# A change to a kernel

A Trainium2 kernel in Tile. Each change is traced through the code before it is run; then its result is given, and at the end why.

## The inputs

From the reference program:

~~~python
D_MODEL = 1024
BATCH = 1
SEQ = 1024
DEPTH = 1
DEC_BATCH = 8
DEC_SEQ = 1
PAST_LEN = 8192
PAGE_SIZE = 128
MIX_WIDTH = D_MODEL
POOL_WIDTH = MIX_WIDTH // 2
POOL_WINDOWS = (2, 4, 8, 16)
POOL_GROUPS = len(POOL_WINDOWS)
POOL_GROUP_WIDTH = POOL_WIDTH // POOL_GROUPS
POOL_BUF = max(POOL_WINDOWS) - 1
GLA_WIDTH = MIX_WIDTH - POOL_WIDTH
GLA_HEADS = 4
GLA_DV = GLA_WIDTH // GLA_HEADS
GLA_DK = GLA_DV // 2
GLA_KEY_WIDTH = GLA_HEADS * GLA_DK
GLA_GATE_RANK = 16
GLA_GATE_NORM = 16.0
GLA_CHUNK = 64
MEM_TOKENS = 256
MEM_HEADS = 4
MEM_HEAD_DIM = D_MODEL // MEM_HEADS
D_FF = 4 * D_MODEL
EPS = 1e-6
SPLITS = (POOL_WIDTH, POOL_WIDTH + GLA_KEY_WIDTH, POOL_WIDTH + 2 * GLA_KEY_WIDTH,
          POOL_WIDTH + 2 * GLA_KEY_WIDTH + GLA_WIDTH, POOL_WIDTH + 2 * GLA_KEY_WIDTH + 2 * GLA_WIDTH)
IN_COLS = POOL_WIDTH + 2 * GLA_KEY_WIDTH + 2 * GLA_WIDTH + GLA_GATE_RANK
kernel_name = 'hybrid_pool_gla_memxattn_step'
~~~

The reference program's inputs, by name, type and shape:

~~~text
x_prompt: float32 [1, 1024, 1024]
x_sample: float32 [8, 1, 1024]
state_pool: float32 [1, 8, 15, 512]
state_gla: float32 [1, 8, 4, 64, 128]
cache_mem_k: float32 [1, 8, 256, 4, 256]
cache_mem_v: float32 [1, 8, 256, 4, 256]
mem_prompt: float32 [1, 256, 1024]
norm_mix_g: float32 [1, 1024]
w_in: float32 [1, 1024, 2064]
w_forget_up: float32 [1, 16, 256]
b_forget: float32 [1, 256]
w_pool: float32 [1, 4, 128, 128]
pool_scale: float32 [1, 512]
gla_norm_g: float32 [1, 4, 128]
w_out: float32 [1, 1024, 1024]
mem_norm_g: float32 [1, 1024]
w_km: float32 [1, 1024, 1024]
w_vm: float32 [1, 1024, 1024]
norm_mem_g: float32 [1, 1024]
w_qm: float32 [1, 1024, 1024]
w_om: float32 [1, 1024, 1024]
norm_ffn_g: float32 [1, 1024]
w_up: float32 [1, 1024, 4096]
w_down: float32 [1, 4096, 1024]
norm_final_g: float32 [1024]
~~~

## The kernel

This version passes the check below. Parts that the changes do not touch are left out, as marked.

~~~python
from contextlib import ExitStack
import concourse.bass as bass
import concourse.tile as tile
from concourse import mybir
from concourse.masks import make_identity
from concourse._compat import with_exitstack
F32 = mybir.dt.float32
F32R = mybir.dt.float32r
AF = mybir.ActivationFunctionType
ALU = mybir.AluOpType
AX = mybir.AxisListType
PSUM = bass.MemoryType.PSUM
DRAM = bass.MemoryType.DRAM
P = 128
D = 1024
KC = D // P
TP = 1024
NB = 8
NT = TP + NB
# ... lines 20 to 27 left out
MT = 256
MC = MT // P
MH = 4
MD = 256
FF = 4096
FC = 4
FB = FF // (FC * P)
HA = 512
HB = NT - HA
EPS = 1e-6
LN_SHIFT = 44
LN2 = 0.6931471805599453
START_A = "m0 l1 m1 l0 x0 x1 x2"
START_B = "l2 K0 S q0 R x3 K1 x4 K2 l3 e0 t0 e1 l4 L q1 e2 t1"
START_C = ("q2 X0 X1 l5 K3 X2 X3 q4 f0 K4 K5 e3 e4 e5 l6 t2 X4 q3 f1 K6 t4 f2 N l7 K7 f3 f4 X5 e7 X6 f5 t3 t7 r f6 e6 "
           "t5 X7 t6 f7")
GLA = ("P0 m a0 P2 v b0 m n0 m P3 m m P1 o0 m a1 t0 a2 . b1 n1 . m b2 a3 . m n2 m s0 s1 . b3 o1 m ... t1 n3 m m . "
# ... lines 45 to 51 stand in the diff
@with_exitstack
def body(ctx, tc, a, o):
    nc = tc.nc
    V, A, G, PE, SY = nc.vector, nc.scalar, nc.gpsimd, nc.tensor, nc.sync
    const = ctx.enter_context(tc.tile_pool(name="const", bufs=1))
    S = ctx.enter_context(tc.tile_pool(name="S", bufs=19))
    dr = ctx.enter_context(tc.tile_pool(name="dr", bufs=1, space=DRAM))
    tmp = ctx.enter_context(tc.tile_pool(name="tmp", bufs=4))
    front = ctx.enter_context(ExitStack())
    sm = front.enter_context(tc.tile_pool(name="sm", bufs=2))
    wp = front.enter_context(tc.tile_pool(name="wp", bufs=2))
    front_p = ctx.enter_context(ExitStack())
    mp = front_p.enter_context(tc.tile_pool(name="mp", bufs=2, space=PSUM))
    accp = front_p.enter_context(tc.tile_pool(name="accp", bufs=2, space=PSUM))
    BANKS = NG
    def slot(shape, dt=F32, name="slot"):
        return S.tile(shape, dt, tag="s", name=name)
    def T(name, n=NT):
        return tmp.tile([P, n], F32, tag="t", name=name)
    def f(x):
        return x.bitcast(F32)
# ... lines 73 to 76 left out
    def gains(*names):
        rows = [a[nm][0] if nm == "gla_norm_g" else a[nm][0].rearrange("(c p) -> c p", p=P) for nm in names]
        n = sum(r.shape[0] for r in rows)
# ... lines 80 to 82 left out
        for nm, r in zip(names, rows):
            SY.dma_start(grow[i:i + r.shape[0]], r)
            gv[nm] = gcol[:, i:i + r.shape[0]]
            i += r.shape[0]
# ... lines 87 to 92 left out
    mem = slot([P, MC, D], F32, "mem")
    for c in range(MC):
        SY.dma_start(mem[:, c, :], a["mem_prompt"][0, c * P:(c + 1) * P, :])
# ... lines 96 to 103 left out
    G.affine_select(out=mask, in_=mask, compare_op=ALU.is_ge, fill=0.0, base=0, pattern=[[1, P]], channel_multiplier=-1)
    icnt = const.tile([P, 16], F32, name="icnt")
    G.iota(icnt, pattern=[[1, 16]], base=1, channel_multiplier=0, allow_small_or_imprecise_dtypes=True)
    V.reciprocal(out=icnt, in_=icnt)
    NR = NB * NBUF
    selw = const.tile([P, 4, NB], F32, name="selw")
    for gi, w in enumerate(POOL_W):
        V.memset(selw[:, gi, :], 1.0 / w)
        G.affine_select(out=selw[:, gi, :], in_=selw[:, gi, :], compare_op=ALU.is_ge, fill=0.0,
                        base=-(16 - w), pattern=[[-NBUF, NB]], channel_multiplier=1)
        G.affine_select(out=selw[:, gi, :], in_=selw[:, gi, :], compare_op=ALU.is_ge, fill=0.0,
# ... lines 115 to 117 left out
    for t, r in ((sel2, 0), (sel2b, NB)):
        V.memset(t, 1.0)
        G.affine_select(out=t, in_=t, compare_op=ALU.is_equal, fill=0.0, base=-r, pattern=[[-1, NB]],
                        channel_multiplier=1)
    V.tensor_tensor(out=sel2, in0=sel2, in1=sel2b, op=ALU.add)
    gains_turn()
    def split(dst_hi, dst_lo, src, scale=None, eng=None):
        if scale is None:
            A.copy(out=dst_hi, in_=src)
            (eng or V).tensor_tensor(out=dst_lo, in0=src, in1=f(dst_hi), op=ALU.subtract)
        else:
            A.activation(out=dst_hi, in_=src, func=AF.Copy, scale=scale)
            V.scalar_tensor_tensor(out=dst_lo, in0=src, scalar=scale, in1=f(dst_hi), op0=ALU.mult, op1=ALU.subtract)
    def two(t):
        return t[:, 0, :], t[:, 1, :]
    def load_w(src, name):
        n = src.shape[1]
        K = src.shape[0] // P
        sv = src.rearrange("(k p) c -> p k c", p=P)
        out = []
        for k in range(0, K, 4):
            raw = wp.tile([P, 4, n], F32, tag="raw", name=name, bufs=3)
            SY.dma_start(raw, sv[:, k:k + 4, :])
            hi = wp.tile([P, 4, n], F32R, tag="whi", name=name + "h", bufs=3)
            lo = wp.tile([P, 4, n], F32R, tag="wlo", name=name + "l", bufs=3)
            split(hi, lo, raw)
            out += [(hi[:, i, :], lo[:, i, :]) for i in range(4)]
        return out
    ALL = [(g * GS, g * GS + GS) for g in range(NG)]
    HALVES = [[(0, HA)], [(HA, HA + HB // 2), (HA + HB // 2, NT)]]
    def gemm_steps(src, X, name, cols=ALL):
        W = src if isinstance(src, list) else load_w(src, name)
        acc = accp.tile([P, BANKS, 512], F32, tag="acc", name="acc")
        yield acc[:, :len(cols), :cols[0][1] - cols[0][0]]
        for k in range(len(W)):
            hi, lo = W[k]
            for i, (w, j) in enumerate(((hi, 0), (hi, 1), (lo, 0))):
                for g, (c0, c1) in enumerate(cols):
                    PE.matmul(acc[:, g, :c1 - c0], w, X[k][j][:, c0:c1],
                              start=(k == 0 and i == 0), stop=(k == len(W) - 1 and i == 2))
            yield
    def gemm_chunk(src, X, name):
        it = gemm_steps(src, X, name)
        acc = next(it)
        for _ in it:
# ... lines 163 to 165 left out
    def begin(src, X, name, n, done, *args, cols=ALL):
        assert not going
        it = gemm_steps(src, X, name, cols)
        going.append((it, next(it), [n], done, args))
# ... lines 170 to 176 left out
    def rsqrt_(out, v, t):
        A.activation(out=t, in_=v, func=AF.Ln, scale=2.0 ** -LN_SHIFT)
        A.activation(out=out, in_=t, func=AF.Exp, scale=-0.5, bias=expb[:out.shape[0]])
        A.activation(out=t, in_=out, func=AF.Square)
        V.tensor_tensor(out=t, in0=t, in1=v, op=ALU.mult)
        A.activation(out=t, in_=t, func=AF.Copy, scale=-0.5, bias=1.5)
        V.tensor_tensor(out=out, in0=out, in1=t, op=ALU.mult)
# ... lines 184 to 196 left out
    def tokens_rsqrt():
        V.tensor_scalar(out=tn[:, 1, :], in0=tn[:, 0, :], scalar1=1.0 / D, scalar2=EPS, op0=ALU.mult, op1=ALU.add)
        rsqrt_(tn[:, 0, :], tn[:, 1, :], tn[:, 2, :])
    def tokens_sum(ss, name):
# ... lines 201 to 203 left out
        v, t = T("v"), T("vt")
        r = sm.tile([P, NT], F32, tag="rbc", name=name, bufs=1)
        V.tensor_scalar(out=g3(v), in0=pt[:, :, :GS], scalar1=1.0 / D, scalar2=EPS, op0=ALU.mult, op1=ALU.add)
        rsqrt_(r, v, t)
        rr.append(r)
    def tokens_spread(name):
        r = sm.tile([P, NT], F32, tag="rbc", name=name, bufs=1)
        spread(r, tn[:, 0, :], NT)
        rr.append(r)
    rr = []
    class SumSq:
        def __init__(self):
            self.ss = T("ss")
            self.n = 0
        def add(self, x):
            if self.n == 0:
                A.activation(out=self.ss, in_=x, func=AF.Square)
            else:
                sq = T("sq")
                A.activation(out=sq, in_=x, func=AF.Square)
                eng = V if self.n == KC - 1 else G
                eng.tensor_tensor(out=self.ss, in0=self.ss, in1=sq, op=ALU.add)
# ... lines 226 to 229 left out
    mv_d = dr.tile([P, MC, D], F32, name="mv_d")
    xd = dr.tile([KC, P, NT], F32, name="xd")
    mn = [slot([P, KC, MT], F32R, "mn%d" % j) for j in range(2)]
    mr = sm.tile([P, 3, MC], F32, tag="mr", name="mr", bufs=1)
    rm = sm.tile([P, MT], F32, tag="k1", name="rm")
    WK, H, FW, xt = {}, [], [], []
    def k_load(c):
        w = WK[c] = slot([P, 2, KC, P], F32R, "wk")
        src = a["w_km"][0][:, c * P:(c + 1) * P].rearrange("(k p) c -> p k c", p=P)
        for i in range(2):
            ks = slice(4 * i, 4 * i + 4)
            raw = wp.tile([P, 4, P], F32, tag="raw", name="wkm", bufs=3)
            SY.dma_start(raw, src[:, ks])
            split(w[:, 0, ks], w[:, 1, ks], raw, eng=(V, G)[i])
    def x_load(i):
        if i < 4:
            t = slot([P, 2, D], F32, "xt%d" % i)
            SY.dma_start(t, a["x_prompt"][0, i * 2 * P:(i + 1) * 2 * P, :].rearrange("(c p) d -> p c d", p=P))
        else:
            t = slot([NB, D], F32, "xs")
            SY.dma_start(t, a["x_sample"][:, 0, :])
        xt.append(t)
    def x_square(i):
        if i < 4:
            for j in range(2):
                A.activation(out=T("junk", D), in_=xt[i][:, j, :], func=AF.Square,
                             accum_out=tn[:, 0, 2 * i + j:2 * i + j + 1])
        else:
            A.activation(out=T("junk", D)[:NB], in_=xt[i], func=AF.Square, accum_out=tn[:NB, 0, NCH:])
    def mem_square():
        for c in range(MC):
            A.activation(out=T("junk", D), in_=mem[:, c, :], func=AF.Square, accum_out=mr[:, 0, c:c + 1])
        V.tensor_scalar(out=mr[:, 0, :], in0=mr[:, 0, :], scalar1=1.0 / D, scalar2=EPS, op0=ALU.mult, op1=ALU.add)
        rsqrt_(mr[:, 1, :], mr[:, 0, :], mr[:, 2, :])
    def mem_turn(c):
        for k in range(0, KC, 4):
# ... lines 266 to 269 left out
            mg = T("mg", 4 * P).rearrange("p (k n) -> p k n", k=4)
            V.tensor_tensor(out=mg, in0=pt, in1=gv["mem_norm_g"][:, k:k + 4].unsqueeze(2).broadcast_to([P, 4, P]),
                            op=ALU.mult)
            split(mn[0][:, k:k + 4, ms], mn[1][:, k:k + 4, ms], mg)
# ... lines 274 to 282 left out
        V.tensor_tensor(out=mkT[:, c, :], in0=WK.pop(c)[:, 0, :MT], in1=rm, op=ALU.mult)
# ... lines 284 to 288 left out
    def x_chunk(k):
        xT = T("xT")
# ... lines 291 to 294 left out
        V.tensor_copy(out=xT, in_=acc.rearrange("p g n -> p (g n)")[:, :NT])
        h = slot([P, 2, NT], F32R, "h%d" % k)
        split(h[:, 0, :], h[:, 1, :], xT, g_mix[:, k:k + 1])
        A.dma_start(xd[k], xT)
        H.append(two(h))
    def f_load():
        fraw = sm.tile([P, KC, 16], F32, tag="k05", name="fraw")
        with nc.allow_non_contiguous_dma(reason="16 columns"):
            SY.dma_start(fraw, w_in[:, 2048:2064].rearrange("(k p) c -> p k c", p=P))
        for k in range(0, KC, 4):
            t = sm.tile([P, 4, P], F32R, tag="k2", name="fw")
            V.memset(f(t), 0.0)
            split(t[:, :, 0:16], t[:, :, 16:32], fraw[:, k:k + 4, :])
            FW.extend(t[:, i, :] for i in range(4))
    def f_part(k):
        if k == 0:
            FW.append(accp.tile([P, BANKS, 512], F32, tag="acc", name="accf"))
# ... lines 312 to 343 left out
    V.tensor_tensor(out=g3(flow[:32]), in0=acc[:32, :, :GS], in1=g3(r1[:32]), op=ALU.mult)
    for i in range(2):
        SY.dma_start(wfu[16 * i:16 * i + 16], a["w_forget_up"][0])
    SY.dma_start(sp, a["state_pool"][0].rearrange("b j c -> (b j) c"))
    for b in range(NB):
        SY.dma_start(o["pool_s"][0, b, 0:NBUF - 1, :], sp[b * NBUF + 1:(b + 1) * NBUF, :])
    w_down = a["w_down"][0].rearrange("(j k p) c -> p j k c", j=2, p=P)
    UK = FF // (4 * P)
    wsd = {n: dr.tile([KC, P, UK, P], F32, name="wsd" + n) for n in "21"}
    def down_sums(u):
        m, k0 = u // 4, 4 * (u % 4)
        ws = slot([P, 3, 4, P], F32, "ws")
        for x, (i, j) in enumerate(((1, 0), (0, 0), (1, 1))):
            c0 = (i * KC // 2 + m) * P
            SY.dma_start(ws[:, x], w_down[:, j, k0:k0 + 4, c0:c0 + P])
        for x, n in enumerate("21"):
            V.tensor_tensor(out=ws[:, x], in0=ws[:, x], in1=ws[:, 2], op=ALU.add)
            SY.dma_start(wsd[n][u // 2][:, k0 % UK:k0 % UK + 4, :], ws[:, x])
# ... lines 362 to 366 left out
    Z = slot([P, 2, NT], F32, "Z")
    Y = slot([P, 2, NT], F32, "Y")
# ... lines 369 to 374 left out
    def forget():
        keep = T("keep", TP)
# ... lines 377 to 383 left out
        V.scalar_tensor_tensor(out=Y, in0=Z, scalar=-1.0, in1=Z, op0=ALU.mult, op1=ALU.max)
        A.activation(out=Y, in_=Y, func=AF.Exp, scale=-1.0)
        A.activation(out=Y, in_=Y, func=AF.Ln, bias=1.0)
        V.scalar_tensor_tensor(out=Z, in0=Z, scalar=0.0, in1=Y, op0=ALU.min, op1=ALU.subtract)
# ... lines 388 to 391 left out
        V.tensor_copy(out=ce, in_=zb[:, :, :, :, 63])
# ... lines 393 to 397 left out
        V.tensor_tensor(out=el, in0=em, in1=elm, op=ALU.mult)
# ... lines 399 to 401 left out
    PL = [slot([P, 2, NT], F32, "pl%d" % i) for i in range(2)]
    win_s = sm.tile([P, 4, NB], F32, tag="wins", name="win_s", bufs=1)
    ul = sm.tile([P, 4, NBUF + NB], F32, tag="ul", name="ul", bufs=1)
    def pool_in(gi):
        acc = win(UC + gi, "wu")
        U = T("U", PAD + NT)
        V.memset(U[:, :PAD], 0.0)
        V.tensor_tensor(out=g3(U[:, PAD:]), in0=acc, in1=g3(r1), op=ALU.mult)
        V.tensor_copy(out=ul[:, gi, :], in_=U[:, PAD + TP - NBUF:PAD + NT])
        return U
    def pool_win(gi, U):
        w = POOL_W[gi]
        s_, n, i = U, 1, 0
        ab = [T("W%d" % i, PAD + NT) for i in range(min(2, gi + 1))]
        while n < w:
            d_ = ab[i % 2]
            lo_ = 2 * n - 1
            G.tensor_tensor(out=d_[:, lo_:PAD + TP], in0=s_[:, lo_:PAD + TP], in1=s_[:, lo_ - n:PAD + TP - n], op=ALU.add)
            s_, n, i = d_, 2 * n, i + 1
        pl = PL[gi // 2][:, gi % 2, :]
        V.scalar_tensor_tensor(out=pl[:, w - 1:TP], in0=s_[:, PAD + w - 1:PAD + TP], scalar=1.0 / w,
                               in1=U[:, PAD + w - 1:PAD + TP], op0=ALU.mult, op1=ALU.subtract)
        V.tensor_tensor(out=pl[:, :w - 1], in0=s_[:, PAD:PAD + w - 1], in1=icnt[:, :w - 1], op=ALU.mult)
        V.tensor_tensor(out=pl[:, :w - 1], in0=pl[:, :w - 1], in1=U[:, PAD:PAD + w - 1], op=ALU.subtract)
        V.scalar_tensor_tensor(out=pl[:, TP:NT], in0=U[:, PAD + TP:PAD + NT], scalar=1.0 / w - 1.0, in1=win_s[:, gi, :],
                               op0=ALU.mult, op1=ALU.add)
    M = [None] * KC
    def pool_out(gi):
        ptp = mp.tile([P, 4, P], F32, tag="m", name="ptp")
        PE.transpose(ptp[:NBUF + NB, 0, :], ul[:, gi, :], ident)
        V.tensor_copy(out=pout[:, gi * P:(gi + 1) * P], in_=ptp[:NBUF + NB, 0, :])
        pr = slot([P, 2, NT], F32R, "pr")
        split(pr[:, 0, :], pr[:, 1, :], PL[gi // 2][:, gi % 2, :])
# ... lines 435 to 439 left out
        t = slot([P, 2, NT], F32R, "mp%d" % gi)
        split(g3(t[:, 0, :]), g3(t[:, 1, :]), acc[:, :, :GS], psc[:, gi:gi + 1])
# ... lines 442 to 446 left out
    def keys(p):
        if p == 0:
            kinv.append(slot([P, 2, TP], F32, "kinv"))
        acc = win(KCC + p, "wk")
        t = T("kt")
        V.tensor_tensor(out=g3(t), in0=acc, in1=g3(r1), op=ALU.mult)
        G.tensor_tensor(out=kinv[0][:, p, :], in0=t[:, :TP], in1=E2[:, p, :TP], op=ALU.mult)
        V.tensor_copy(out=ks[:, p, :], in_=t[:, TP:])
    def queries(p):
        if p == 0:
            qd.append(slot([P, 2, TP], F32, "qd"))
        acc = win(QC + p, "wq")
        t = T("qt")
        V.scalar_tensor_tensor(out=g3(t), in0=acc, scalar=DK ** -0.5, in1=g3(r1), op0=ALU.mult, op1=ALU.mult)
        G.tensor_tensor(out=qd[0][:, p, :], in0=t[:, :TP], in1=E1[:, p, :TP], op=ALU.mult)
# ... lines 462 to 465 left out
    def gates(h):
        if h % 2 == 0:
            gt.append(slot([P, 2, NT], F32, "gt%d" % (h // 2)))
        acc = win(GC + h, "wg")
        t = T("g")
        e = T("ge")
        V.tensor_tensor(out=g3(t), in0=acc, in1=g3(r1), op=ALU.mult)
        A.activation(out=e, in_=t, func=AF.Exp, scale=-1.0)
        A.activation(out=e, in_=e, func=AF.Copy, bias=1.0)
        V.reciprocal(out=e, in_=e)
        V.scalar_tensor_tensor(out=gt[h // 2][:, h % 2, :], in0=t, scalar=g_gla[:, h:h + 1], in1=e,
                               op0=ALU.mult, op1=ALU.mult)
    vtok = []
    def values(h):
        if h == 0:
            vtok.extend(slot([P, 4, GH * DV], F32, "vtok%d" % i) for i in range(2))
        acc = win(VC + h, "wv")
        t = T("vt")
        V.tensor_tensor(out=g3(t), in0=acc, in1=g3(r1), op=ALU.mult)
# ... lines 485 to 494 left out
        V.tensor_copy(out=vst[:, h * DV:(h + 1) * DV], in_=pt[:NB, 0, :])
# ... lines 496 to 498 left out
    V.tensor_copy(out=win_s, in_=pts[:, :, :NB])
# ... lines 500 to 524 left out
    zb_ = slot([P, 2, 2, 4 * P], F32, "zb")
    sbufs = [zb_[:, 0, i, :].rearrange("p (h n) -> p h n", h=GH) for i in range(2)]
    qzs = [zb_[:, 1, i, :].rearrange("p (q two n) -> p q two n", q=2, two=2) for i in range(2)]
    G.memset(zb_, 0.0)
# ... lines 529 to 532 left out
    Mo = [[slot([P, 2, NT], F32R, "mo%d%d" % (i, j)) for j in range(2)] for i in range(2)]
# ... lines 534 to 538 left out
    def gla1(c):
# ... lines 540 to 542 left out
        for i in range(2):
            r = slice(64 * i, 64 * i + 64)
            G.tensor_copy(out=qz[r, :, i, :], in_=qd[r, :, cs])
# ... lines 546 to 548 left out
        kt = GK[c] = sm.tile([P, 2 * P], F32, tag="k1", name="ktok")
# ... lines 550 to 553 left out
        V.tensor_tensor(out=sb[:64], in0=pss[:64], in1=mask[:64].unsqueeze(1).broadcast_to([64, GH, P]), op=ALU.mult)
        V.tensor_tensor(out=sb[64:, :, 64:], in0=pss[64:, :, 64:],
                        in1=mask[64:, 64:].unsqueeze(1).broadcast_to([64, GH, 64]), op=ALU.mult)
    def gla2(c):
        cs = slice(c * P, (c + 1) * P)
        acc, kt, sb = GA[c], GK.pop(c), sbufs[c % 2]
        vt = vtok[c // 4][:, c % 4, :]
        psu = acc[:, 2, 2 * P:].rearrange("p (q n) -> p q n", q=2)
        for h in range(GH):
            p, r = half(h)
            PE.matmul(psu[r, p, :], kt[:, h * DK:(h + 1) * DK], vt[:, h * DV:(h + 1) * DV], start=True, stop=True)
# ... lines 565 to 569 left out
        for p in range(2):
            PE.matmul(pso[:, 2 * p:2 * p + 2, :], qd[:, p, cs], stz[:, p], start=True, stop=False, skip_group_check=True)
            for h in (2 * p, 2 * p + 1):
                PE.matmul(pso[:, h, :], sb[:, h, :], vt[:, h * DV:(h + 1) * DV], start=False, stop=True,
# ... lines 574 to 579 left out
    def gla3(c):
        acc = GA.pop(c)
        pso = acc[:, 1, :].rearrange("p (h n) -> p h n", h=GH)
        ob = GO[c] = sm.tile([P, GH, P], F32, tag="k2", name="ob")
# ... lines 584 to 586 left out
        V.tensor_scalar(out=rn[:, 0, :], in0=rn[:, 0, :], scalar1=1.0 / DV, scalar2=EPS, op0=ALU.mult, op1=ALU.add)
# ... lines 588 to 590 left out
    def gla4(c):
# ... lines 592 to 596 left out
        om = sm.tile([P, GH, P], F32, tag="k2", name="om")
        for i in range(2):
            V.tensor_tensor(out=om[:, 2 * i:2 * i + 2, :], in0=pto[:, 2 * i:2 * i + 2, :], in1=gt[i][:, :, cs], op=ALU.mult)
            split(Mo[i][0][:, :, cs], Mo[i][1][:, :, cs], om[:, 2 * i:2 * i + 2, :])
    mv_out = {}
    def mv_unit(n):
        c, k0 = n // 4, 2 * (n % 4)
        if k0 == 0:
            mv_out["acc"] = mp.tile([P, MC, 256], F32, tag="m", name="accv")
        acc = mv_out["acc"]
        raw = wp.tile([P, 2, 256], F32, tag="raw", name="wvm", bufs=3)
# ... lines 608 to 614 stand in the diff
                    PE.matmul(acc[:, m, :], mn[x][:, k0 + kk, m * P:(m + 1) * P], y[:, kk, :],
                              start=(k0 == 0 and kk == 0 and q == 0 and m == 0),
                              stop=(k0 == KC - 2 and kk == 1 and q == 2 and m == MC - 1), skip_group_check=True)
        if k0 == KC - 2:
            t = sm.tile([P, MC, 256], F32, tag="k2", name="mvq")
            for m in range(MC):
                A.activation(out=t[:, m, :], in_=acc[:, m, :], func=AF.Copy, scale=mr[:, 1, m:m + 1])
            SY.dma_start(mv_d[:, :, c * 256:(c + 1) * 256], t)
            SY.dma_start(o["mv"][0, 0, :, c, :].rearrange("(m p) d -> p m d", p=P), t)
    vdr = dr.tile([NB, GH * DV], F32, name="vdr")
    sg = []
    def sample_state(*ps):
        if not sg:
            sg.append(slot([P, 2, NB, DV], F32, "sg"))
            SY.dma_start(vdr, vst)
        for p in ps:
            SY.dma_start(sg[0][:, p], a["state_gla"][0, :, 2 * p:2 * p + 2].rearrange("b h d v -> (h d) b v"))
            vb = T("vb", NB * DV).rearrange("p (b n) -> p b n", b=NB)
            for i in range(2):
                h = 2 * p + i
                SY.dma_start(vb[64 * i:64 * i + 64], vdr[:, h * DV:(h + 1) * DV].unsqueeze(0).broadcast_to([64, NB, DV]))
# ... lines 636 to 639 left out
            SY.dma_start(o["gla_s"][0, :, 2 * p:2 * p + 2].rearrange("b h d v -> (h d) b v"), sg[0][:, p])
    def sample_out():
# ... lines 642 to 646 left out
        V.tensor_copy(out=osm[:, 0].rearrange("p (q h) b -> p q h b", q=2), in_=pto.rearrange("p q b h -> p q h b"))
# ... lines 648 to 650 left out
        V.tensor_scalar(out=osm[:, 1], in0=ptn, scalar1=1.0 / DV, scalar2=EPS, op0=ALU.mult, op1=ALU.add)
        rsqrt_(osm[:, 2], osm[:, 1], osm[:, 3])
        V.tensor_tensor(out=osm[:, 0], in0=osm[:, 0], in1=osm[:, 2], op=ALU.mult)
        for i in range(2):
            hh = slice(2 * i, 2 * i + 2)
            V.tensor_tensor(out=osm[:, 0, hh], in0=osm[:, 0, hh], in1=gt[i][:, :, TP:], op=ALU.mult)
            split(Mo[i][0][:, :, TP:], Mo[i][1][:, :, TP:], osm[:, 0, hh])
# ... lines 658 to 662 left out
    def x0_load(c):
        X0[c] = T("x0")
        SY.dma_start(X0[c], xd[c])
    def out_done(acc, c, i):
# ... lines 667 to 670 left out
        x0 = X0.pop(c)
        V.tensor_tensor(out=g3(x0), in0=acc, in1=g3(x0), op=ALU.add)
        SY.dma_start(xd[c], x0)
        if i == 0:
            return
        h = slot([P, 2, NT], F32R, "hm%d" % c)
        split(h[:, 0, :], h[:, 1, :], x0, g_nm[:, c:c + 1])
        if c == 0:
            ss1.append(SumSq())
        ss1[0].add(x0)
        HM.append(two(h))
# ... lines 682 to 686 left out
    SY.dma_start(o["gla_p"][0, 0].rearrange("(q h) d v -> (h d) q v", q=2), st_)
    SY.dma_start(o["pool_p"][0, 0], pout[:NBUF])
    SY.dma_start(o["pool_s"][0, :, NBUF - 1, :], pout[NBUF:])
# ... lines 690 to 696 left out
    def softmax_rows(p, ps, n, nm, rows=P):
        mx = sm.tile([P, 4], F32, tag="mx", name="mx")
        V.tensor_reduce(out=mx[:rows, :n], in_=ps, op=ALU.max, axis=AX.X, negate=True)
# ... lines 700 to 702 left out
        V.reciprocal(out=su[:rows, :n], in_=su[:rows, :n])
# ... lines 704 to 709 left out
    def sample_scores(h, *bbs):
        for bb in bbs:
            kt = tmp.tile([P, 2, MC, MD], F32, tag="t", name="kt")
            for m in range(MC):
                SY.dma_start(kt[:, :, m, :],
                             a["cache_mem_k"][0, bb:bb + 2, m * P:(m + 1) * P, h, :].rearrange("b p d -> p b d"))
            qb = sm.tile([P, 2, MD], F32, tag="k2", name="qb")
            SY.dma_start(qb, qdr[h, bb:bb + 2].unsqueeze(0).broadcast_to([P, 2, MD]))
            for b in range(2):
                for m in range(MC):
                    n = m * NB + bb + b
                    V.scalar_tensor_tensor(out=kt[:, b, m, :], in0=kt[:, b, m, :], scalar=1.0, in1=qb[:, b, :],
                                           op0=ALU.mult, op1=ALU.mult, accum_out=ssc[:, h, n:n + 1])
    def sample_p(h):
# ... lines 724 to 726 left out
        pss = sm.tile([NB, 1, MT], F32, tag="k1", name="pss")
        softmax_rows(pss, pts[:NB, 0:1, :], 1, "s", NB)
        SP[h] = pss
    KV = {}
    def load_kv(h):
        kvr = tmp.tile([P, 2, 2, MT], F32, tag="t", name="kvr")
# ... lines 733 to 739 stand in the diff
            vt = slot([P, 4, MC, MD], F32, "vt")
            for m in range(MC):
                SY.dma_start(vt[:, :, m, :],
                             a["cache_mem_v"][0, b4:b4 + 4, m * P:(m + 1) * P, h, :].rearrange("b p d -> p b d"))
# ... lines 744 to 750 stand in the diff
        ptt = mp.tile([P, 2, MT], F32, tag="m", name="ptt")
        for m in range(MC):
            PE.transpose(ptt[:, 0, m * NB:(m + 1) * NB], pss[:, 0, m * P:(m + 1) * P], ident[:NB, :NB])
        for m in range(MC):
            d0, d1 = m * 2 * NB, m * 2 * NB + 33 * (NB - 1) + 1
# ... lines 756 to 758 left out
    def sample_pv(h, part):
# ... lines 760 to 762 left out
        for bb in ((0, 2), (4, 6))[part]:
            vs = SV.pop((h, bb))
            for b in range(2):
                for m in range(MC):
                    for j in range(2):
                        PE.matmul(psv[:2 * NB, 0, :], pz[h % 2][:, bb + b, m, :], vs[:, j, b, m, :],
                                  start=(bb + b + m + j == 0), stop=(bb + b + m + j == NB + MC - 1))
        if part == 0:
            return
        cs_ = sm.tile([2 * NB, MD], F32, tag="k1", name="cs_")
        V.tensor_copy(out=cs_, in_=psv[:2 * NB, 0, :])
# ... lines 774 to 776 left out
        VS[h] = sm.tile([P, 2, NB], F32, tag="vs", name="vs", bufs=4)
        V.tensor_copy(out=VS[h], in_=ptc[:, :, :NB])
    def queries_mem(c):
        begin(a["w_qm"][0][:, c * P:(c + 1) * P], HM, "wqm", KC, queries_done, c)
    def queries_done(acc, c):
        t = T("qm")
        V.scalar_tensor_tensor(out=g3(t), in0=acc, scalar=MD ** -0.5, in1=g3(rr[-1]), op0=ALU.mult, op1=ALU.mult)
        qh = slot([P, 2, NT], F32R, "q%d" % c)
        split(qh[:, 0, :], qh[:, 1, :], t)
        Q.append(two(qh))
        qsm[c] = sm.tile([P, NB], F32, tag="qsm", name="qsm")
        V.tensor_copy(out=qsm[c], in_=t[:, TP:])
    qsm = {}
    def sample_q(c):
# ... lines 791 to 793 left out
        V.tensor_copy(out=qt, in_=pt[:NB, 0, :])
        SY.dma_start(qdr[c // 2, :, (c % 2) * P:(c % 2 + 1) * P], qt)
    C, PP, PT = {}, {}, {}
    def scores(h, tt):
        acc = accp.tile([P, BANKS, 512], F32, tag="acc", name="accsc")
        av = acc[:, :2, :].rearrange("p x (y n) -> p (x y) n", y=2)
        for i in range(4):
            ts_ = slice((4 * tt + i) * P, (4 * tt + i + 1) * P)
            n = 0
            for kk in range(2):
                for x, y in ((0, 0), (0, 1), (1, 0)):
                    PE.matmul(av[:, i, :], Q[2 * h + kk][x][:, ts_], KV[h][:, y, 0, kk, :],
# ... lines 806 to 810 left out
    def turn(h, tt):
        pp = PP.pop((h, tt))
        pT = PT[h, tt] = slot([P, 2, MC, 512], F32R, "pT")
        for m in range(MC):
# ... lines 815 to 817 left out
            split(pT[:, 0, m, :], pT[:, 1, m, :], pt.rearrange("p i n -> p (i n)"))
    def context(h, tt):
        pT = PT.pop((h, tt))
        acc = accp.tile([P, BANKS, 512], F32, tag="acc", name="accpv")
        for j in range(2):
            hd = slice(j * P, (j + 1) * P)
            for m in range(MC):
                for i, (x, y) in enumerate(((0, 0), (0, 1), (1, 0))):
                    PE.matmul(acc[:, j, :], KV[h][:, x, 1, m, hd], pT[:, y, m, :],
                              start=(m == 0 and i == 0), stop=(m == MC - 1 and i == 2))
        for j in range(2):
            if tt == 0:
                C[2 * h + j] = two(slot([P, 2, NT], F32R, "c%d" % (2 * h + j)))
            hi, lo = C[2 * h + j]
            ts_ = slice(tt * 512, (tt + 1) * 512)
            split(hi[:, ts_], lo[:, ts_], acc[:, j, :])
    def sample_ctx(h):
        for j in range(2):
            hi, lo = C[2 * h + j]
            split(hi[:, TP:], lo[:, TP:], VS[h][:, j, :])
    STEPS = {'g': queries_mem, 'N': lambda: tokens_sum(ss1.ss, "r2"), 'q': sample_q, 'k': load_kv, 'S': scores,
             'T': turn, 'C': context, 's': sample_scores, 'V': sample_v4, 'w': sample_p, 'z': sample_pt, 'p': sample_pv,
             'x': sample_ctx, 'O': lambda c: add_ctx(c)}
    TH = [slice(0, HA), slice(HA, NT)]
    ss2 = T("ss2")
# ... lines 843 to 846 left out
    def add_ctx(c, half=None):
        begin(a["w_om"][0][:, c * P:(c + 1) * P], C, "wom", KC, ctx_done, c, half,
              cols=ALL if half is None else HALVES[half])
    def ctx_done(acc, c, half):
        if half != 1:
            if c % 2 == 0:
                HN.append(slot([P, 2, NT], F32, "hn%d" % (c // 2)))
            SY.dma_start(hn(c), xd[c])
        cs = slice(0, NT) if half is None else TH[half]
        x = hn(c)[:, cs]
        xg = x.rearrange("p (g n) -> p g n", g=acc.shape[1])
        V.tensor_tensor(out=xg, in0=acc, in1=xg, op=ALU.add)
        SY.dma_start(xd[c][:, cs], x)
        if c == 0:
            A.activation(out=ss2, in_=x, func=AF.Square)
        else:
            sq = T("sq2")[:, cs]
            A.activation(out=sq, in_=x, func=AF.Square)
            eng = V if c == KC - 1 else G
            eng.tensor_tensor(out=ss2[:, cs], in0=ss2[:, cs], in1=sq, op=ALU.add)
    def norm(half):
        if not r3:
            r3.append(sm.tile([P, NT], F32, tag="rbc", name="r3", bufs=1))
# ... lines 870 to 873 left out
        n = TH[half].stop - TH[half].start
        v, t = T("v3")[:, :n], T("vt3")[:, :n]
        V.tensor_scalar(out=v.rearrange("p (g n) -> p g n", g=len(cols)), in0=pt[:, :len(cols), :n // len(cols)],
                        scalar1=1.0 / D, scalar2=EPS, op0=ALU.mult, op1=ALU.add)
        rsqrt_(r3[0][:, TH[half]], v, t)
    def normalise(c, half):
        x = hn(c)[:, TH[half]]
        V.scalar_tensor_tensor(out=x, in0=x, scalar=g_ffn[:, c:c + 1], in1=r3[0][:, TH[half]],
                               op0=ALU.mult, op1=ALU.mult)
    HK = KC // 2
    MU = FF // (2 * P)
    fd = {n: dr.tile([MU, P, HA if n in "247" else HB], F32, name="fd" + n) for n in "1234567"}
    P1 = []
    TT = {}
    def t_split(name, kk, src):
        if kk % 2 == 0:
            TT.setdefault(name, []).append(slot([P, 2, 2, HB], F32R, "T" + name))
        t = TT[name][kk // 2]
        n = src.shape[1]
        split(t[:, kk % 2, 0, :n], t[:, kk % 2, 1, :n], src)
    def t_first(kk):
        for c in (kk, HK + kk):
            normalise(c, 0)
        t_split("1", kk, hn(kk)[:, :HA])
        t_split("2", kk, hn(HK + kk)[:, :HA])
    def t_rest(kk):
        for c in (kk, HK + kk):
            normalise(c, 1)
        b11, b12 = hn(kk)[:, :HA], hn(kk)[:, HA:]
        b21, b22 = hn(HK + kk)[:, :HA], hn(HK + kk)[:, HA:]
        t = T("t1")[:, :HB]
        V.tensor_tensor(out=t[:, :HA], in0=b12[:, :HA], in1=b11, op=ALU.subtract)
        V.tensor_copy(out=t[:, HA:], in_=b12[:, HA:])
        t_split("5", kk, t)
        t_split("3", kk, b22)
        t = T("t3")[:, :HB]
        V.tensor_tensor(out=t, in0=b22, in1=b12, op=ALU.subtract)
        t_split("7", kk, t)
        V.tensor_tensor(out=t[:, :HA], in0=t[:, :HA], in1=b11, op=ALU.add)
        t_split("6", kk, t)
        V.tensor_tensor(out=t[:, :HA], in0=t[:, :HA], in1=b21, op=ALU.subtract)
        t_split("4", kk, t[:, :HA])
    def w_split(src):
        hi = wp.tile([P, HK, P], F32R, tag="whi", name="wuph", bufs=3)
        lo = wp.tile([P, HK, P], F32R, tag="wlo", name="wupl", bufs=3)
        split(hi, lo, src)
        return [(hi[:, k, :], lo[:, k, :]) for k in range(HK)]
# ... lines 921 to 923 left out
    def product(to, W, name, first=True):
        t = TT[name]
        for k in range(HK):
            hi, lo = W[k]
            for i, (w, j) in enumerate(((hi, 0), (hi, 1), (lo, 0))):
# ... lines 929 to 934 left out
    def first_products(m):
        acc = accp.tile([P, BANKS, 512], F32, tag="acc", name="acc12")
        product([(acc[:, 0, :HA], 0, HA)], load_w(w_up_block(0, 0, m), "wup"), "1")
        if m % 4 == 0:
            P1.append(slot([P, 4, HB], F32, "p1"))
            G.memset(P1[-1][:, :, HA:], 0.0)
        p1, c11 = P1[-1][:, m % 4, :HA], T("c11", HA)
        A.copy(out=p1, in_=acc[:, 0, :HA])
        product([(acc[:, 1, :HA], 0, HA)], load_w(w_up_block(0, 1, m), "wup"), "2")
        V.tensor_tensor(out=c11, in0=acc[:, 1, :HA], in1=p1, op=ALU.add)
        relu2(c11)
        A.dma_start(fd["2"][m], c11)
    def other_products(m):
        w4 = slot([P, 4, HK, P], F32, "w4")
        for i in range(2):
            for j in range(2):
# ... lines 951 to 958 stand in the diff
        s1 = wp.tile([P, HK, P], F32, tag="raw", name="s1", bufs=3)
        V.tensor_tensor(out=s1, in0=w4[:, 2], in1=w4[:, 3], op=ALU.add)
        V.tensor_tensor(out=w4[:, 2], in0=w4[:, 0], in1=w4[:, 2], op=ALU.subtract)
        V.tensor_tensor(out=w4[:, 0], in0=s1, in1=w4[:, 0], op=ALU.subtract)
        V.tensor_tensor(out=w4[:, 1], in0=w4[:, 1], in1=w4[:, 0], op=ALU.subtract)
# ... lines 964 to 967 left out
        va, ta = both(accp.tile([P, BANKS, 512], F32, tag="acc", name="acc67"))
        product(ta, w_split(w4[:, 0]), "6")
        V.tensor_tensor(out=g2(c12), in0=va, in1=g2(p1), op=ALU.add)
        vc, tc_ = both(accp.tile([P, BANKS, 512], F32, tag="acc", name="acc53"))
        product(tc_, w_split(s1), "5")
# ... lines 973 to 978 stand in the diff
        V.tensor_tensor(out=u3[:, :HA], in0=u3[:, :HA], in1=d, op=ALU.subtract)
        product(tc_, w_split(w4[:, 1]), "3", first=False)
        V.tensor_tensor(out=g2(c12), in0=vc, in1=g2(c12), op=ALU.add)
        w = w4.rearrange("p a k n -> p (a k n)")
        b12, b21, b22 = c12, u3[:, :HA], c22
        relu2(b22)
        A.dma_start(fd["5"][m], b22)
        relu2(b21)
        f7, f1, f3 = w[:, :HA], w[:, HB:2 * HB], w[:, 2 * HB:3 * HB]
        V.tensor_tensor(out=f7, in0=b21, in1=b22[:, :HA], op=ALU.add)
        G.dma_start(fd["7"][m], f7)
        V.tensor_tensor(out=f1, in0=b11, in1=b22, op=ALU.add)
        G.dma_start(fd["1"][m], f1)
        V.tensor_tensor(out=b21, in0=b21, in1=b11[:, :HA], op=ALU.subtract)
        G.dma_start(fd["4"][m], b21)
        relu2(b12)
        V.tensor_tensor(out=f3, in0=b12, in1=b22, op=ALU.subtract)
        G.dma_start(fd["3"][m], f3)
        V.tensor_tensor(out=b12, in0=b12, in1=b11, op=ALU.add)
        G.dma_start(fd["6"][m], b12)
    run(ATTN)
    front_p.close()
    mp = ctx.enter_context(tc.tile_pool(name="mpd", bufs=2, space=PSUM, reuse_waits="tile"))
    accp = ctx.enter_context(tc.tile_pool(name="accpd", bufs=3, space=PSUM, reuse_waits="tile"))
    BANKS = 2
    for half in range(2):
        for c in range(1, KC):
            add_ctx(c, half)
# ... lines 1007 to 1010 left out
                t_first(c - 2)
    for m in range(MU):
        first_products(m)
        if m == 0:
            norm(1)
# ... lines 1016 to 1032 stand in the diff
    MD_ = KC // 2
    X = {}
    DOWN = [("2", None, None, [(1, 0, ALU.add), (1, 1, ALU.subtract)]),
            ("3", [(0, 0)], None, [(0, 1, ALU.add), (1, 1, ALU.add)]),
            ("1", None, None, [(0, 0, ALU.add), (1, 1, ALU.add)]),
            ("6", [(1, 0), (0, 0)], ALU.subtract, [(1, 1, ALU.add)]),
            ("5", [(0, 0), (0, 1)], ALU.add, [(0, 0, ALU.subtract), (0, 1, ALU.add)]),
            ("4", [(1, 1)], None, [(0, 0, ALU.add), (1, 0, ALU.add)]),
            ("7", [(0, 1), (1, 1)], ALU.subtract, [(0, 0, ALU.add)])]
    def width(n):
# ... lines 1043 to 1053 stand in the diff
            raw.append(wp.tile([P, UK, P], F32, tag="raw", name="wdn", bufs=4))
            if b is None:
                src = wsd[n][2 * m + q]
            else:
                src = w_down[:, b[1], q * UK:(q + 1) * UK, (b[0] * MD_ + m) * P:(b[0] * MD_ + m + 1) * P]
            SY.dma_start(raw[-1], src)
        if op is not None:
            V.tensor_tensor(out=raw[0], in0=raw[0], in1=raw[1], op=op)
        if keep:
            w = slot([P, 2, UK, P], F32R, "wd")
            hi, lo = w[:, 0], w[:, 1]
        else:
            hi = wp.tile([P, UK, P], F32R, tag="whi", name="wdnh", bufs=2)
            lo = wp.tile([P, UK, P], F32R, tag="wlo", name="wdnl", bufs=2)
        split(hi, lo, raw[0])
        return hi, lo
    def down_part(to, n, W, q):
        for k in range(UK):
            ff = F[n][(q * UK + k) // 2]
            for i, (x, y) in enumerate(((0, 0), (0, 1), (1, 0))):
                for acc, c0, c1 in to:
                    PE.matmul(acc, W[x][:, k, :], ff[:, y, k % 2, c0:c1], start=(q == 0 and k == 0 and i == 0),
                              stop=(q == 1 and k == UK - 1 and i == 2))
    def g2(x):
        return x.rearrange("p (g n) -> p g n", g=2)
    def down_acc(n):
        if width(n) == HA:
            acc = mp.tile([P, 512], F32, tag="m", name="accd")
            return acc, [(acc, 0, HA)]
        acc = accp.tile([P, 2, 512], F32, tag="acc", name="accd2")
        return acc[:, :, :HB // 2], [(acc[:, g, :HB // 2], g * HB // 2, (g + 1) * HB // 2) for g in range(2)]
    def down_add(acc, outs, m):
        for i, j, op in outs:
            if len(acc.shape) == 2:
                x = X[i, j][:, m, :HA]
                V.tensor_tensor(out=x, in0=x, in1=acc, op=op)
            else:
                x = g2(X[i, j][:, m, :])
                V.tensor_tensor(out=x, in0=x, in1=acc, op=op)
    def turn_out(pt, t, c):
        n = min(P, NT - t * P)
        PE.transpose(pt[:n], X[c // 4, t // 4 if t < NCH else 1][:, c % 4, t % 4 * P:t % 4 * P + n] if t < NCH else
                     X[c // 4, 1][:, c % 4, HA:], ident)
# ... lines 1097 to 1099 left out
    def finish(t):
# ... lines 1101 to 1104 left out
        y = T("y", D).rearrange("p (x n) -> p x n", x=2)[:n]
        sc = sm.tile([P, 4], F32, tag="fin", name="sc")[:n]
        A.activation(out=y, in_=pt[:n], func=AF.Square, accum_out=sc[:, 0:1])
        V.tensor_scalar(out=sc[:, 1:2], in0=sc[:, 0:1], scalar1=1.0 / D, scalar2=EPS, op0=ALU.mult, op1=ALU.add)
        rsqrt_(sc[:, 2:3], sc[:, 1:2], sc[:, 3:4])
        V.scalar_tensor_tensor(out=y, in0=pt[:n], scalar=sc[:, 2:3], in1=gfin[:n], op0=ALU.mult, op1=ALU.mult)
        SY.dma_start(rows(t), y)
    def x2_load(i, j, m):
        if m == 0:
# ... lines 1114 to 1120 stand in the diff
    for d, (n, blocks, op, outs) in enumerate(DOWN[:-1]):
        nxt = DOWN[d + 1][0]
        todo = list(range(MU // 2))
        for m in range(MD_):
            for j in {"2": ((1, 0), (1, 1)), "3": ((0, 1),), "1": ((0, 0),)}.get(n, ()):
                x2_load(*j, m)
            acc, to = down_acc(n)
            for q in range(2):
                down_part(to, n, W.pop(0) if W else down_w(n, blocks, op, m, q), q)
                factor(nxt, todo.pop(0))
            down_add(acc, outs, m)
            if n == "4":
                if m == 0:
                    gfin = slot([P, 2, 512], F32, "gfin")
                    SY.dma_start(gfin.rearrange("p x n -> p (x n)"),
                                 a["norm_final_g"].unsqueeze(0).broadcast_to([P, D]))
                for t in ((4, 5), (6, 7), (NCH,), ())[m]:
                    finish(t)
        F.pop(n)
    n, blocks, op, outs = DOWN[-1]
    for m in range(2):
        acc, to = down_acc(n)
        for q in range(2):
            down_part(to, n, down_w(n, blocks, op, m, q), q)
# ... lines 1145 to 1152 stand in the diff
        for q in range(2):
            down_part([(acc, c0, c0 + HA // 2)], n, W[m, q], q)
        x = X[0, 0][:, m, c0:c0 + HA // 2]
        V.tensor_tensor(out=x, in0=x, in1=acc, op=ALU.add)
    def last_sum(i, cs, p):
        x = cs.start // 512
        gs = slice(cs.start % 512, cs.start % 512 + cs.stop - cs.start)
        for t in range(2):
            A.activation(out=junk[:, cs], in_=p[t], func=AF.Square, accum_out=sc[:, i, t:t + 1])
        if i:
            V.tensor_tensor(out=sc[:, 0, :2], in0=sc[:, 0, :2], in1=sc[:, i, :2], op=ALU.add)
        for t in range(2):
            V.tensor_tensor(out=ys[t][:, cs], in0=p[t], in1=gfin[:, x, gs], op=ALU.mult)
    for m in (2, 3):
        last_part(0, m)
    last = [accp.tile([P, 2, 512], F32, tag="acc", name="ptl") for _ in range(2)]
# ... lines 1169 to 1183 left out
    V.tensor_scalar(out=sc[:, 1, :2], in0=sc[:, 0, :2], scalar1=1.0 / D, scalar2=EPS, op0=ALU.mult, op1=ALU.add)
    rsqrt_(sc[:, 2, :2], sc[:, 1, :2], sc[:, 3, :2])
    for t in range(2):
        for x in range(2):
            y = ys[t][:, x * 512:(x + 1) * 512]
# ... lines 1189 to 1193 left out
            SY.dma_start(rows(2 + t)[:, x], y)
_INS = ['x_prompt', 'x_sample', 'state_pool', 'state_gla', 'cache_mem_k', 'cache_mem_v', 'mem_prompt',
        'norm_mix_g', 'w_in', 'w_forget_up', 'b_forget', 'w_pool', 'pool_scale', 'gla_norm_g', 'w_out',
        'mem_norm_g', 'w_km', 'w_vm', 'norm_mem_g', 'w_qm', 'w_om', 'norm_ffn_g', 'w_up', 'w_down', 'norm_final_g']
# ... lines 1198 to 1208 left out
def kernel(**inputs):
# ... lines 1210 to 1212 left out
    nc = build({n: inputs[n].shape for n in _INS})
    r = run_bass_kernel_spmd(nc, [arrays], core_ids=[0])
    return tuple(r.results[0][f"out_{n}"] for n, _ in _OUTS)
~~~

## The check

Each version is built for the chip and then run in the instruction-level simulator with its race detector on. The run must end, and the outputs must be finite and agree with the reference within bounds. A version can fail by a data race, a semaphore race, a deadlock, NaN or inf, wrong values, a read of memory that it has not written, or a refusal by the build. The simulator fills memory that was never written with NaN and refuses most reads of bytes that still belong to an earlier tile. Tile gives a tile its slot at its first write; tiles of one tag take their slots in the order in which the code first writes them, while other ready work may be reordered; a deadlock over slots is found when the kernel is built. The race detector takes semaphore waits and drains, with what follows from them, as order. Queue order serves between TensorE's matmuls and transposes, except in the row-tile case below; on another engine it does not order a compute instruction's write after an earlier compute instruction's read, whatever the distance. It also counts as data races, when nothing orders them, two engines on one PSUM bank and 32-partition quadrant, reads included; two matmuls from different row tiles of one tiling mode into one bank and quadrant; and two Pool instructions in which different Q7 cores both read or both write the same 16 partitions, the cores being counted from each operand's start partition. A wait on an engine's compute instruction covers its earlier compute instructions. Most reads of SBUF or PSUM bytes last written under another tensor's name are refused, padding included.

## Change 1, to the kernel above

~~~diff
--- before.py
+++ after.py
@@ -45,7 +45,7 @@
        "o2 a4 t2 b4 t3 . n4 m ... a5 o3 m b5 .... n5 a6 o4 b6 t4 t5 m . n6 . a7 x . m . b7 o5 ... n7 . o6 .... t6 "
        "o7 . t7 ...")
 ATTN = ("g0 ..... V00 N ... k0 g1 ........ q0 g2 .. q1 .. S00 .... T00 g3 . S01 ..... C00 T01 s00 V04 . s02 . s06 "
-        "s04 w0 z0 g4 .. k1 q2 C01 .. S10 .... q3 g5 p00 k2 S11 p01 q4 . s12 T10 .. s16 .. C10 s14 . T11 . x0 V10 "
+        "s04 g4 .. k1 q2 C01 .. w0 z0 S10 .... q3 g5 p00 k2 S11 p01 q4 . s12 T10 .. s16 .. C10 s14 . T11 . x0 V10 "
         "s10 . g6 C11 q5 . s20 . w1 s24 .. z1 S20 p10 k3 V14 s26 .... T20 g7 .. S21 .... s22 . T21 . C20 q7 V20 q6 "
         "s32 S30 w2 V24 p11 C21 O0 .. s34 x1 z2 s30 T30 S31 p20 V30 C30 p21 s36 w3 T31 . x2 V34 z3 p30 ... C31 p31 "
         "x3 ..")
@@ -608,7 +608,7 @@
         SY.dma_start(raw, a["w_vm"][0][k0 * P:(k0 + 2) * P, c * 256:(c + 1) * 256].rearrange("(k p) c -> p k c", p=P))
         hi = wp.tile([P, 2, 256], F32R, tag="whi", name="wvmh", bufs=3)
         lo = wp.tile([P, 2, 256], F32R, tag="wlo", name="wvml", bufs=3)
-        split(hi, lo, raw, eng=G)
+        split(hi, lo, raw)
         for kk in range(2):
             for q, (x, y) in enumerate(((0, hi), (0, lo), (1, hi))):
                 for m in range(MC):
@@ -733,7 +733,7 @@
         SY.dma_start(kvr[:, 0], mkT_d[:, 2 * h:2 * h + 2, :])
         SY.dma_start(kvr[:, 1], mv_d[:, :, h * MD:(h + 1) * MD])
         KV[h] = slot([P, 2, 2, 2, MT], F32R, "kv")
-        split(KV[h][:, 0], KV[h][:, 1], kvr, eng=G)
+        split(KV[h][:, 0], KV[h][:, 1], kvr)
     SV, SP = {}, {}
     def sample_v4(h, *b4s):
         for b4 in b4s:
@@ -744,7 +744,7 @@
             for bb in (0, 2):
                 vs = SV[h, b4 + bb] = slot([P, 2, 2, MC, MD], F32R, "vs")
                 for b in range(2):
-                    split(vs[:, 0, b], vs[:, 1, b], vt[:, bb + b], eng=G)
+                    split(vs[:, 0, b], vs[:, 1, b], vt[:, bb + b])
     def sample_pt(h):
         pss = SP.pop(h)
         pzf = pz[h % 2].rearrange("p b m r -> p (b m r)")
@@ -951,8 +951,6 @@
                 SY.dma_start(w4[:, 2 * i + j], w_up_block(i, j, m).rearrange("(k p) c -> p k c", p=P))
         t = T("c12", 2 * HB)
         b11, c12 = t[:, :HB], t[:, HB:]
-        G.memset(b11[:, HA:], 0.0)
-        G.dma_start(b11[:, :HA], fd["2"][m])
         p1 = P1[m // 4][:, m % 4, :]
         t = T("c2", 2 * HB)
         u3, c22 = t[:, :HB], t[:, HB:]
@@ -973,6 +971,8 @@
         A.copy(out=g2(c22), in_=vc)
         d = mp.tile([P, 512], F32, tag="m", name="acc4")
         product([(d, 0, HA)], w_split(w4[:, 3]), "4")
+        G.memset(b11[:, HA:], 0.0)
+        SY.dma_start(b11[:, :HA], fd["2"][m])
         product(ta, w_split(w4[:, 2]), "7", first=False)
         V.tensor_tensor(out=g2(u3), in0=va, in1=g2(p1), op=ALU.add)
         V.tensor_tensor(out=c22, in0=u3, in1=c22, op=ALU.add)
@@ -1016,17 +1016,18 @@
         if m % 2 and m < 2 * HK:
             t_rest(m // 2)
     F = {}
-    def first_factor(j):
-        ff = slot([P, 2, 2, HA], F32R, "F2")
-        for k in range(2):
-            t = wp.tile([P, HA], F32, tag="raw", name="fac2", bufs=3)
-            G.dma_start(t, fd["2"][2 * j + k])
-            split(ff[:, 0, k], ff[:, 1, k], t)
-        F.setdefault("2", []).append(ff)
+    def factor_rows(n, j):
+        return fd[n][2 * j:2 * j + 2].rearrange("k p n -> p k n")
+    def factor_split(n, t):
+        ff = slot([P, 2, 2, t.shape[2]], F32R, "F" + n)
+        split(ff[:, 0], ff[:, 1], t)
+        F.setdefault(n, []).append(ff)
     for m in range(MU):
         other_products(m)
-        if m in (5, 9, 13):
-            first_factor(len(F.get("2", [])))
+        if m % 4 == 3:
+            t = P1[m // 4].rearrange("p a n -> p (a n)")[:, :2 * HA].rearrange("p (k n) -> p k n", k=2)
+            SY.dma_start(t, factor_rows("2", m // 4))
+            factor_split("2", t)
     front.close()
     sm = ctx.enter_context(tc.tile_pool(name="smd", bufs=2, reuse_waits="tile"))
     wp = ctx.enter_context(tc.tile_pool(name="wpd", bufs=2, reuse_waits="tile"))
@@ -1043,11 +1044,12 @@
         return HA if n in "247" else HB
     def factor(n, j):
         w = width(n)
-        t = T("fac", 2 * w).rearrange("p (k n) -> p k n", k=2)
-        G.dma_start(t, fd[n][2 * j:2 * j + 2].rearrange("k p n -> p k n"))
-        ff = slot([P, 2, 2, w], F32R, "F" + n)
-        split(ff[:, 0], ff[:, 1], t)
-        F.setdefault(n, []).append(ff)
+        if n == "2":
+            t = wp.tile([P, 2, w], F32, tag="raw", name="fac2", bufs=4)
+        else:
+            t = T("fac", 2 * w).rearrange("p (k n) -> p k n", k=2)
+        SY.dma_start(t, factor_rows(n, j))
+        factor_split(n, t)
     def down_w(n, blocks, op, m, q, keep=False):
         raw = []
         for b in blocks or [None]:
@@ -1114,7 +1116,7 @@
             X[i, j] = slot([P, MD_, HB], F32, "x%d%d" % (i, j))
             if j == 0:
                 G.memset(X[i, j][:, :, HA:], 0.0)
-        G.dma_start(X[i, j][:, m, :TH[j].stop - TH[j].start], xd[i * MD_ + m][:, TH[j]])
+        SY.dma_start(X[i, j][:, m, :TH[j].stop - TH[j].start], xd[i * MD_ + m][:, TH[j]])
     W = [down_w("2", None, None, 0, q) for q in range(2)]
     while len(F["2"]) < MU // 2:
         factor("2", len(F["2"]))
@@ -1145,8 +1147,9 @@
         down_add(acc, outs, m)
     W = {(m, q): down_w(n, blocks, op, m, q, True) for m in (2, 3) for q in range(2)}
     sc = sm.tile([P, 4, 3], F32, tag="fin3", name="sc3", bufs=1)
-    ys = [T("yl", D) for _ in range(2)]
-    junk = T("junk", D)
+    ys = slot([P, 2, D], F32, "yl")
+    ys = [ys[:, t] for t in range(2)]
+    junk = slot([P, D], F32, "junk")
     def last_part(g, m):
         acc = mp.tile([P, 512], F32, tag="m", name="accl")[:, :HA // 2]
         c0 = g * HA // 2
~~~

### Trace

1. The diff in order:
   - ATTN: tokens `w0 z0` move from before `g4` to after `C01 ..`.
   - mv_unit, load_kv, sample_v4: `eng=G` dropped, so the low half of `split` is made by VectorE.
   - other_products: the `b11` memset and load move after product "4"; the load goes to SY.
   - first_factor goes; factor_rows and factor_split arrive. F["2"] row pairs 0 to 3 are staged in P1 (tag "s") at m = 3, 7, 11, 15.
   - factor: SY load; for "2" the staging is wp tag "raw", bufs=4.
   - x2_load: SY instead of G.
   - Tail: `ys` and `junk` become slots of S, not tmp tiles.

2. ATTN. Does `w0` still follow its scores, and `z0` still precede `p00`? `s00 s02 s06 s04` all stand before `g4`, and `p00` stands after `S10 .... q3 g5`. `sample_p` sets `SP[h] = pss` and `sample_pt` pops it; the two tokens stay adjacent. The `pss` tile has tag "k1" with 2 buffers, and nothing printed claims that tag between them.

3. Do the moved tokens upset the gemm in flight? `begin` asserts `not going`, with n = KC = 8. From g4 to g5 the dots are 2 + 2 + 4 = 8 both before and after. The moved work now runs with an acc open, but `w1` and `z1` already run inside g6's window (`g6 C11 q5 . s20 . w1 s24 .. z1`). `sample_pt` draws `ptt` from mp, not from accp. The allocation at the head of `sample_p` is in left-out lines; h = 1 executes the same lines under an open gemm. pz[0] is written by z0, read by p00 and p01, and next written by z2, later in the list. The suspicion closes.

4. The split engine. `split(hi, lo, raw)` becomes `A.copy(out=dst_hi, in_=src)` and then `V.tensor_tensor(... in1=f(dst_hi), op=ALU.subtract)`. The operands raw, kvr, vt, hi and lo are all SBUF tiles starting at partition 0. The Trainium skill warns of a hang for a VectorE instruction whose two SBUF inputs start in different quadrants; here both start in quadrant 0. VectorE taking a PSUM input does not arise. The arithmetic is the same subtraction, with float32 data viewed through `f`.

5. b11. Is it read before its new write? `b11, c12 = t[:, :HB], t[:, HB:]`; printed reads of b11 are `f1` (`in0=b11, in1=b22`), `b21 - b11[:, :HA]` and `b12 + b11`, all after product "7". The memset covers columns 512 to 519 and the load 0 to 511, so all 520 are written. Lines 964 to 967 are left out; no printed use there needs b11. The first write of tile c12 is now `V.tensor_tensor(out=g2(c12), in0=va, ...)`, still before c2's first write `A.copy(out=g2(c22), in_=vc)`, so the order on tmp's tag is c12 then c2. The load moves F32 to F32, needing no cast, so SY may carry it.

6. P1 as staging. At m = 3, is P1[0] finished? Its reads `g2(p1)` for m = 0 to 3 all occur inside other_products, the last (`out=g2(u3), in0=va, in1=g2(p1)`) before the new DMA; the DMA overwrites elements read at m = 0 and m = 1, so Tile adds the write-after-read wait for those reads. Shape: [P, 4, 520] flattens to 2080 elements; `[:, :2 * HA]` is 1024, viewed as [P, 2, 512]. The source `fd["2"][0:2]` rearranges to [P, 2, 512]. Those rows were written by `A.dma_start(fd["2"][m], c11)` in first_products for all 16 m before other_products begins. m = 7 takes P1[1] and rows 2, 3; m = 15 takes P1[3] and rows 6, 7. The split reads exactly the 1024 elements just loaded, under the same tile name.

7. Indices of F["2"]. After the loop it holds j = 0, 1, 2, 3; `while len(F["2"]) < MU // 2` then gives factor("2", 4) to 7. Order is right: `F[n][(q * UK + k) // 2]` wants row pairs 0 to 7.

8. Slots during other_products: T5, T3, T7, T6, T4 take 2 each = 10; P1 4; w4 1; F2 1 at m = 3: 16 of 19. At m = 7: 10 + 3 + 1 + 2 = 16. At m = 15: 10 + 1 + 1 + 4 = 16. No shortage.

9. factor "2" through wp "raw". One tile is 2 * 512 * 4 = 4096 B; `wdn` is [P, 8, 128] * 4 = 4096 B with bufs=4, the same count. The two preceding `down_w("2", ...)` each release raw after their split; factor_split reads each staging tile at once. None of these tiles holds raw across a wait on a later raw.

10. Slots in the DOWN loop. At "3": F3 8 + F1 8 + X 3 = 19. At "1": 8 + 8 + 4 = 20, but the eighth factor follows `down_part` of m = 3, by which F1[0..3] have had their last reads. At "4" with gfin the total is 21; the seventh and eighth factors follow the m = 3 parts, which free four F4 tiles at q = 0. These counts are as before the change.

11. The tail. Do `ys` and `junk` fit? F7 8, X 4, gfin 1, kept W `(m, q)` 4, ys 1, junk 1: 8 + 4 + 1 + 4 + 1 + 1 = 19, against `bufs=19`. Step 10's F4 tiles are released once product "4" ends, and nothing of the tail is needed for that. The fit is exact. Lines 1169 to 1183 are left out; no printed line takes another slot there. Sizes: [P, 2, 1024] is 8192 B and [P, 1024] is 4096 B, below the 8320 B of [P, 4, 520].

12. The tail's writes. junk is first written by `A.activation(out=junk[:, cs], ...)`, ys by `V.tensor_tensor(out=ys[t][:, cs], ...)`. `ys = [ys[:, t] ...]` yields [P, 1024] views, so `ys[t][:, cs]` and `y` keep their shapes. Writing junk before ys reverses the order of the calls, but both have slots free without waiting for the other.

13. x2_load through SY. Target and source are F32, and the X columns past HA are still memset for j = 0. DRAM tile `xd` was written earlier through SY; Tile's semaphores order it.

14. Weighing: no certain fault was met. The riskiest new access is the pair `ys` and `junk` in S, bringing the tail to exactly 19; it is closed by `bufs=19` and the release of F4 before it. The next is the DMA into P1, closed by the write-after-read wait on the `g2(p1)` reads whose elements it overwrites. The forecast is that the version passes.

Verdict before the run: it passes the check (chance of passing: 83 in 100).

### Result

The version passed the check.

## Why change 1 passed

A near version was refused by the build:

~~~text
ValueError: only gpsimd can initiate dmas that cast (dtypes that differ, or float32r to float32r), but attempted to cast in_=AP(tensor=Tile(name='fd2_4263', shape=VecI64([16, 128, 512]), dtype=dt.float32r, base_partition=0, manual_sbuf_range=None, manual_base_name=None, donated_from=None), offset=0, ap=[[512, 128], [65536, 2], [1, 512]], const_val=None, runtime_checks=(), dep_tracking_offset=None) to out=AP(tensor=Tile(name='F2_8513', shape=VecI64([128, 2, 2, 512]), dtype=dt.float32r, base_partition=0, manual_sbuf_range=None, manual_base_name=None, donated_from=None), offset=1024, ap=[[2048, 128], [512, 2], [1, 512]], const_val=None, runtime_checks=(), dep_tracking_offset=None)
[cut]
~~~

From that version to this one (the hunks that bear on the fault; one other is left out):

~~~diff
--- before.py
+++ after.py
@@ -1018,16 +1017,16 @@
             t_rest(m // 2)
     F = {}
-    def raw_split(t, src):
-        SY.dma_start(t[:, 1], src.bitcast(F32R))
-        split(t[:, 0], t[:, 1], f(t[:, 1]))
     def factor_rows(n, j):
         return fd[n][2 * j:2 * j + 2].rearrange("k p n -> p k n")
+    def factor_split(n, t):
+        ff = slot([P, 2, 2, t.shape[2]], F32R, "F" + n)
+        split(ff[:, 0], ff[:, 1], t)
+        F.setdefault(n, []).append(ff)
     for m in range(MU):
-        c12 = other_products(m)
+        other_products(m)
         if m % 4 == 3:
-            ff = slot([P, 2, 2, HA], F32R, "F2")
-            G.tensor_copy(out=ff[:, 1, 0, 0:1], in_=c12[:, 0:1])
-            F.setdefault("2", []).append(ff)
-            raw_split(ff, factor_rows("2", m // 4))
+            t = P1[m // 4].rearrange("p a n -> p (a n)")[:, :2 * HA].rearrange("p (k n) -> p k n", k=2)
+            SY.dma_start(t, factor_rows("2", m // 4))
+            factor_split("2", t)
     front.close()
     sm = ctx.enter_context(tc.tile_pool(name="smd", bufs=2, reuse_waits="tile"))
@@ -1045,23 +1044,29 @@
         return HA if n in "247" else HB
     def factor(n, j):
-        F.setdefault(n, []).append(slot([P, 2, 2, width(n)], F32R, "F" + n))
-        raw_split(F[n][-1], factor_rows(n, j))
+        w = width(n)
+        if n == "2":
+            t = wp.tile([P, 2, w], F32, tag="raw", name="fac2", bufs=4)
+        else:
+            t = T("fac", 2 * w).rearrange("p (k n) -> p k n", k=2)
+        SY.dma_start(t, factor_rows(n, j))
+        factor_split(n, t)
     def down_w(n, blocks, op, m, q, keep=False):
+        raw = []
+        for b in blocks or [None]:
+            raw.append(wp.tile([P, UK, P], F32, tag="raw", name="wdn", bufs=4))
+            if b is None:
+                src = wsd[n][2 * m + q]
+            else:
+                src = w_down[:, b[1], q * UK:(q + 1) * UK, (b[0] * MD_ + m) * P:(b[0] * MD_ + m + 1) * P]
+            SY.dma_start(raw[-1], src)
+        if op is not None:
+            V.tensor_tensor(out=raw[0], in0=raw[0], in1=raw[1], op=op)
         if keep:
             w = slot([P, 2, UK, P], F32R, "wd")
             hi, lo = w[:, 0], w[:, 1]
         else:
-            lo = wp.tile([P, UK, P], F32R, tag="wlo", name="wdnl", bufs=5)
-            hi = wp.tile([P, UK, P], F32R, tag="whi", name="wdnh", bufs=3)
-        if blocks is None:
-            SY.dma_start(lo, wsd[n][2 * m + q].bitcast(F32R))
-        else:
-            raw = [lo] + [T("wdn", UK * P).rearrange("p (k n) -> p k n", k=UK) for _ in blocks[1:]]
-            for r, (i, j) in zip(raw, blocks):
-                src = w_down[:, j, q * UK:(q + 1) * UK, (i * MD_ + m) * P:(i * MD_ + m + 1) * P]
-                SY.dma_start(r, src.bitcast(F32R) if r is lo else src)
-            if op is not None:
-                V.tensor_tensor(out=f(lo), in0=f(lo), in1=raw[1], op=op)
-        split(hi, lo, f(lo))
+            hi = wp.tile([P, UK, P], F32R, tag="whi", name="wdnh", bufs=2)
+            lo = wp.tile([P, UK, P], F32R, tag="wlo", name="wdnl", bufs=2)
+        split(hi, lo, raw[0])
         return hi, lo
     def down_part(to, n, W, q):
~~~

The change moves the factor loads from GpSimd to SY, and what could break is their dtype. A DMA issued from SY may not cast, and the Trainium skill counts any float32r destination as a cast because a float32r source is read as float32. Here nothing on SY is float32r. `fd` is a DRAM tile of F32, `factor_rows` adds no bitcast, and the target `t` is F32 everywhere: a view of `P1[m // 4]`, a `wp.tile(..., F32, tag="raw", name="fac2", bufs=4)`, or `T("fac", 2 * w)`. Only `split` in `factor_split` writes the F32R tile, through ScalarE and VectorE.

The near version skipped the staging. Its `raw_split` ran `SY.dma_start(t[:, 1], src.bitcast(F32R))`, straight into the F32R tile. The message names this DMA: `fd2_4263` read as float32r at `offset=0`, and `F2_8513` written at `offset=1024`, which is `t[:, 1]`. Offset 0 is pair `j = 0`, so it is the m = 3 trip. Its `down_w` held the same pattern with `lo`; that one was not reached.

The staging costs no extra S slot: at m = 15 the count is 10 + 1 + 1 + 4 = 16 of 19. In the tail no printed line uses `X[0, 1]` or `X[1, 1]` after `finish(NCH)` in product "4", so the printed code holds 8 + 2 + 1 + 4 + 1 + 1 = 17 of 19.

The trace in hindsight. The forecast was right. Steps 6 to 11 decided it: the P1 write after its last `g2(p1)` read, the 4096 B "raw" tiles, and the slots of the tail. Step 11 overcounts, and step 14 repeats its 19: `turn_out` reads `X[0, 1]` and `X[1, 1]` only for t from 4 to `NCH`, and those `finish` calls stand in product "4", so two X tiles and not four are live in the tail. The fit holds with two slots to spare in the printed code. The dtype rule was applied to `b11` in step 5 and to X in step 13, but steps 6 and 9 never applied it to the factor loads, the very place where the near version was refused. Step 3 (head of `sample_p`), step 5 (lines 964 to 967) and step 11 (lines 1169 to 1183) rested on left-out lines; the pass settles those doubts for the build and the simulator. A chip run: not run.

To carry over. When a DMA moves from GpSimd to SY, check the dtype on both ends of each moved load: a float32r destination counts as a cast even from a float32r view, so land the data in an F32 tile and let a compute engine write the F32R one.
